# A change to a kernel

A Trainium2 kernel in Tile. Each change is traced through the code before it is run; then its result is given, and at the end why.

## The inputs

From the reference program:

~~~python
D_MODEL = 1024
BATCH = 1
SEQ = 1024
DEPTH = 2
N_MIXERS = 2
HEAD_DIM = 64
N_Q_HEADS = D_MODEL // HEAD_DIM
N_KV_HEADS = N_Q_HEADS // 4
GROUP = N_Q_HEADS // N_KV_HEADS
Q_DIM = N_Q_HEADS * HEAD_DIM
KV_DIM = N_KV_HEADS * HEAD_DIM
QKV_DIM = Q_DIM + 2 * KV_DIM
WINDOW = 128
BLOCK = 128
ROT_DIM = HEAD_DIM // 4
ROPE_THETA = 500000.0
NEG_INF = -1e30
HGRN_DK = 128
HGRN_HEADS = D_MODEL // HGRN_DK
HGRN_DV = D_MODEL // HGRN_HEADS
CHUNK = 64
D_FF = 4 * D_MODEL
NORM_EPS = 1e-5
N_ATTN_LAYERS = (DEPTH + N_MIXERS - 1) // N_MIXERS
N_HGRN_LAYERS = DEPTH // N_MIXERS
kernel_name = "hybrid_swa_sink_hgrn2_sqrelu"
_drawn_inputs = setup_inputs
def setup_inputs(seed: int = 0) -> dict:
    key = jax.random.key(seed)
    ks = jax.random.split(key, 16)
    f32 = jnp.float32
    def nrm(k, shape, scale):
        return jax.random.normal(k, shape, f32) * scale
    x = jax.random.normal(ks[0], (BATCH, SEQ, D_MODEL), f32)
    positions = jnp.broadcast_to(jnp.arange(SEQ, dtype=jnp.int32)[None, :], (BATCH, SEQ))
    return {
        "x": x,
        "positions": positions,
        "mix_norm": 1.0 + nrm(ks[1], (DEPTH, D_MODEL), 0.02),
        "mlp_norm": 1.0 + nrm(ks[2], (DEPTH, D_MODEL), 0.02),
        "final_norm": 1.0 + nrm(ks[3], (D_MODEL,), 0.02),
        "attn_w_qkv": nrm(ks[4], (N_ATTN_LAYERS, D_MODEL, QKV_DIM), D_MODEL ** -0.5),
        "attn_b_qkv": nrm(ks[5], (N_ATTN_LAYERS, QKV_DIM), 0.02),
        "attn_sinks": nrm(ks[6], (N_ATTN_LAYERS, N_Q_HEADS), 0.5),
        "attn_w_o": nrm(ks[7], (N_ATTN_LAYERS, Q_DIM, D_MODEL), Q_DIM ** -0.5),
        "hgrn_w_in": nrm(ks[8], (N_HGRN_LAYERS, D_MODEL, 4 * D_MODEL), D_MODEL ** -0.5),
        "hgrn_g_norm": 1.0 + nrm(ks[9], (N_HGRN_LAYERS, HGRN_HEADS * HGRN_DV), 0.02),
        "hgrn_w_o": nrm(ks[10], (N_HGRN_LAYERS, HGRN_HEADS * HGRN_DV, D_MODEL), D_MODEL ** -0.5),
        "hgrn_lower_bounds": nrm(ks[11], (DEPTH, HGRN_HEADS * HGRN_DK), 0.1),
        "mlp_w_up": nrm(ks[12], (DEPTH, D_MODEL, D_FF), D_MODEL ** -0.5),
        "mlp_w_down": nrm(ks[13], (DEPTH, D_FF, D_MODEL), D_FF ** -0.5),
    }
def setup_inputs(seed=0):
    import zlib
    import numpy as np
    out = dict(_drawn_inputs(seed))
    spreads = {}
    factors = {'mix_norm': 4.24,
     'final_norm': 8.943,
     'attn_sinks': 37.87,
     'hgrn_g_norm': 22.663,
     'hgrn_lower_bounds': 8.0,
     'mlp_norm': 5.717}
    for name, (base, spread) in spreads.items():
        noise = np.random.default_rng([zlib.crc32(name.encode()), seed]).standard_normal(out[name].shape)
        drawn = base * np.exp(spread * noise) if base else spread * noise
        out[name] = __import__('jax').numpy.asarray(drawn.astype(out[name].dtype))
    for name, factor in factors.items():
        out[name] = (out[name] * factor).astype(out[name].dtype)
    return out
~~~

## The kernel

This version passes the check below. Parts that the changes do not touch are left out, as marked.

~~~python
import heapq
from contextlib import ExitStack
import numpy as np
import concourse.bass as bass
import concourse.tile as tile
from concourse import mybir
from concourse.masks import make_identity
F32 = mybir.dt.float32
F32R = mybir.dt.float32r
I32 = mybir.dt.int32
AF = mybir.ActivationFunctionType
ALU = mybir.AluOpType
AX = mybir.AxisListType
P = 128
T = 1024
D = 1024
KT = D // P
NH = 2
TH = T // NH
FF = 4096
MT = FF // P
EPS = 1e-5
N_PAR = 8 * KT
NHQ = 16
NG = 4
HD = 64
ROT = 16
NBLK = T // P
BPH = NBLK // NH
NEG = -1e30
INV_FREQ = [float(v) for v in np.float32(500000.0) ** (-np.arange(0, ROT, 2, dtype=np.float32) / np.float32(ROT))]
MAGIC = 12582912.0
TWO_PI = (6.28125, 2029.0 / 2**20, 2 * np.pi - 6.28125 - 2029.0 / 2**20)
PI_DOWN = float(np.float32(3.1415925))
BUFS = {"a": 57, "t": 9, "m": 5, "x": 2, "s": 4, "sm": 8, "wr": 2, "wh": 5, "wl": 5, "p": 3, "q": 5}
CH = 64
LEVELS = 6
K_SPANS = ((-1, 3), (2, 6), (5, 8))
class View:
    def __init__(self, buf, steps=(), part=None):
        self.buf, self.steps, self.part = buf, steps, part
    def _then(self, *step):
        return View(self.buf, self.steps + (step,), self.part)
    def only(self, *parts):
        return View(self.buf, self.steps, parts)
    def __getitem__(self, key):
        return self._then("__getitem__", (key,), {})
    def bitcast(self, dt):
        return self._then("bitcast", (dt,), {})
    def unsqueeze(self, axis):
        return self._then("unsqueeze", (axis,), {})
    def to_broadcast(self, shape):
        return self._then("to_broadcast", (shape,), {})
    def rearrange(self, pattern, **kw):
        return self._then("rearrange", (pattern,), kw)
    def place(self):
        ap = self.buf.handle()
        for name, args, kw in self.steps:
            ap = getattr(ap, name)(*args, **kw)
        return ap
class Buf:
    def __init__(self, pool, bufs, shape, dtype, tag, name):
        self.pool, self.bufs, self.shape, self.dtype, self.tag, self.name = pool, bufs, shape, dtype, tag, name
        self.tile = None
        self.writer, self.readers = {}, {}
        self.uses = 0
        self.freed = 0.0
    def keys(self, part):
        return set(self.writer) | set(self.readers) if part is None else {*part, None}
    def conflicts(self, part, writes):
        for k in self.keys(part):
            if k in self.writer:
                yield self.writer[k]
            if writes:
                yield from self.readers.get(k, ())
    def note(self, op, part, writes):
        if not writes:
            for k in part or (None,):
                self.readers.setdefault(k, []).append(op)
        elif part is None:
            self.writer, self.readers = {None: op}, {}
        else:
            for k in part:
                self.writer[k], self.readers[k] = op, []
    def handle(self):
        if self.tile is None:
            self.tile = self.pool.tile(self.shape, self.dtype, tag=self.tag, name=self.name, bufs=self.bufs)
        return self.tile
def place(v):
    return v.place() if isinstance(v, View) else v
class Op:
    __slots__ = ("ways", "tail", "bufs", "first", "wait", "ready", "after", "rank", "engine")
LATENCY = 180.0
WEIGH = 1.0
LEAD = 100
EVACUATE = 100
PLAIN = 2
HK = KT // 2
class Schedule:
    def __init__(self):
        self.ops, self.tags, self.lead = [], {}, 0
    def tile(self, pool, bufs, shape, dtype, tag, name):
        return View(Buf(pool, bufs, shape, dtype, tag, name))
    def add(self, ways, outs, ins, tail=0.0):
        op = Op()
        op.ways, op.tail, op.engine = ways, tail, None
        lead = self.lead
        if any(isinstance(v, View) and v.buf.tag == "p" for v in ins):
            lead = max(lead, EVACUATE)
        op.rank, op.ready, op.after, op.first = (len(self.ops) - lead, len(self.ops)), 0.0, [], []
        before, op.bufs = set(), set()
        for views, writes in ((ins, False), (outs, True)):
            for v in views:
                if isinstance(v, View):
                    op.bufs.add(v.buf)
                    before.update(v.buf.conflicts(v.part, writes))
        for views, writes in ((ins, False), (outs, True)):
            for v in views:
                if isinstance(v, View):
                    v.buf.note(op, v.part, writes)
        before.discard(op)
        for b in op.bufs:
            if b.uses == 0:
                op.first.append(b)
                self.tags.setdefault((id(b.pool), b.tag), []).append(b)
            b.uses += 1
        op.wait = len(before) + len(op.first)
        for o in before:
            o.after.append(op)
        for b in op.first:
            b.opener = op
        self.ops.append(op)
    def order(self):
        free_at, pending, ready, done = {}, {}, {}, []
        slots, queue = {}, {}
        for key, bufs in self.tags.items():
            slots[key] = [0.0] * bufs[0].bufs
            queue[key] = list(reversed(bufs))
        def met(op, t):
            op.ready = max(op.ready, t)
            op.wait -= 1
            if op.wait == 0:
                for e in op.ways:
                    heapq.heappush(pending.setdefault(e, []), (op.ready, op.rank, op))
        def give(key):
            while queue[key] and slots[key]:
                met(queue[key].pop().opener, heapq.heappop(slots[key]))
        for op in self.ops:
            if op.wait == 0:
                for e in op.ways:
                    heapq.heappush(pending.setdefault(e, []), (0.0, op.rank, op))
        for key in self.tags:
            give(key)
        def better_elsewhere(op, e, t):
            waiting = sum(o.ways[e][1] for _, o in ready[e] if not o.engine and len(o.ways) == 1)
            for other, (_, cost) in op.ways.items():
                if other != e:
                    ahead = sum(o.ways[other][1] for r, o in ready.get(other, ()) if r < op.rank and not o.engine)
                    if max(t, free_at.get(other, 0.0)) + ahead + cost < t + op.ways[e][1] + WEIGH * waiting:
                        return True
            return False
        while True:
            best = None
            for e in set(pending) | set(ready):
                p, r = pending.setdefault(e, []), ready.setdefault(e, [])
                t = free_at.get(e, 0.0)
                while p and p[0][2].engine:
                    heapq.heappop(p)
                while r and r[0][1].engine:
                    heapq.heappop(r)
                if not r:
                    if not p:
                        continue
                    t = max(t, p[0][0])
                if best is None or t < best[0]:
                    best = (t, e)
            if best is None:
                break
            t, e = best
            p, r = pending[e], ready[e]
            while p and p[0][0] <= t:
                _, rank, op = heapq.heappop(p)
                heapq.heappush(r, (rank, op))
            left, op = [], None
            while r and op is None:
                rank, o = heapq.heappop(r)
                if o.engine:
                    continue
                if len(o.ways) > 1 and better_elsewhere(o, e, t):
                    left.append((rank, o))
                else:
                    op = o
            for x in left:
                heapq.heappush(r, x)
            if op is None:
                free_at[e] = t + 50.0
                continue
            op.engine, cost = e, op.ways[e][1]
            free_at[e] = t + cost
            end = t + cost + op.tail
            done.append(op)
            for o in op.after:
                met(o, end + (LATENCY if e not in o.ways else 0.0))
            for b in op.bufs:
                b.uses -= 1
                b.freed = max(b.freed, end)
                if b.uses == 0:
                    key = (id(b.pool), b.tag)
                    heapq.heappush(slots[key], b.freed + LATENCY)
                    give(key)
        assert len(done) == len(self.ops)
        return done
    def issue(self):
        for op in self.order():
            op.ways[op.engine][0]()
class Net:
    def __init__(self, ctx, tc, io):
        self.nc, self.io = tc.nc, io
        self.s = Schedule()
        self.n = 0
        self.x = None
        self.pool = ctx.enter_context(tc.tile_pool(name="sb", bufs=1))
        self.pp = ctx.enter_context(tc.tile_pool(name="ps", bufs=1, space=bass.MemoryType.PSUM))
        self.dram = ctx.enter_context(tc.tile_pool(name="dr", bufs=1, space=bass.MemoryType.DRAM))
        nc = self.nc
        self.par = self.const((P, N_PAR))
        self.dma(self.par, io["par"], 4 * P * N_PAR)
        self.ones = self.const((P, P))
        self.memset(self.ones, 1.0)
# ... lines 230 to 235 left out
        self.ident = self.const((P, P))
        self.op("Pool", nc.gpsimd.affine_select, [self.ident], [zero], 300,
                self.ident, zero, [[-1, P]], ALU.not_equal, 1.0, base=0, channel_multiplier=1)
    def tile(self, tag, bufs, shape, dt, pool=None):
        self.n += 1
        return self.s.tile(pool or self.pool, bufs, list(shape), dt, tag, f"{tag}{self.n}")
    def const(self, shape, dt=F32):
        return self.tile(f"c{self.n}", 1, shape, dt)
    def a(self, dt=F32, shape=(P, TH)):
        return self.tile("a", BUFS["a"], shape, dt)
    def t(self, dt=F32, shape=(P, TH), tag="t"):
        return self.tile(tag, BUFS[tag], shape, dt)
    def psum(self, tag="p"):
        return self.tile(tag, BUFS[tag], (P, TH), F32, self.pp)
    def op(self, engine, fn, outs, ins, cost, *args, tail=0.0, **kw):
        self.s.add({engine: self.call(fn, *args, **kw) + (cost,)}, outs, ins, tail)
    def call(self, fn, *args, **kw):
        def issue():
            fn(*[place(a) for a in args], **{k: place(v) for k, v in kw.items()})
        return (issue,)
    def dma(self, out, in_, nbytes):
        self.op("SP", self.nc.sync.dma_start, [out], [in_], max(650.0, nbytes / 360.0), out, in_, tail=2000.0)
    def memset(self, out, value, e="DVE"):
        self.op(e, self.engine(e).memset, [out], [], 300, out, value)
    def engine(self, e):
        return self.nc.gpsimd if e == "Pool" else self.nc.vector
    def act(self, out, in_, func, n=TH, bias=None, scale=1.0, accum=None):
        kw, cost = {}, 110 + n * 0.83
        if bias is not None:
            kw["bias"] = bias
            cost += 95
        if not isinstance(scale, float):
            cost += 95
        if accum is not None:
            kw["accum_out"] = accum
            cost += 95
        self.op("ACT", self.nc.scalar.activation, [out] + [accum] * (accum is not None), [in_, bias, scale], cost,
                out, in_, func, scale=scale, **kw)
    def copy(self, out, in_, n=TH, engines=("ACT",), psum=True):
        ways = {"ACT": self.call(self.nc.scalar.copy, out, in_) + (110 + n * 0.83,)}
        ways["DVE"] = self.call(self.nc.vector.tensor_copy, out, in_) + (70 + n * (1.04 if psum else 0.52),)
        self.s.add({e: ways[e] for e in engines}, [out], [in_])
    def tt(self, e, out, x, y, alu, n=TH):
        cost = {"DVE": 70 + n * 1.04, "Pool": 190 + n * 1.9}
        engines = ("DVE", "Pool") if e == "any" else (e,)
        ways = {e: self.call(self.engine(e).tensor_tensor, out, x, y, alu) + (cost[e],) for e in engines}
        self.s.add(ways, [out], [x, y])
    def stt(self, out, x, scalar, y, op0, op1, n=TH):
        self.op("DVE", self.nc.vector.scalar_tensor_tensor, [out], [x, scalar, y], 70 + n * 1.04,
                out, x, scalar, y, op0, op1)
    def ts(self, e, out, x, s1, s2, op0, op1=None, n=TH, psum=False):
        cost = 70 + n * (1.04 if psum else 0.52) if e == "DVE" else 190 + n * 0.8
        rest = () if op1 is None else (op1,)
        self.op(e, self.engine(e).tensor_scalar, [out], [x, s1, s2], cost, out, x, s1, s2, op0, *rest)
    def mm(self, out, lhsT, rhs, start, stop, n=TH, rate=1.0, **kw):
        self.op("PE", self.nc.tensor.matmul, [out], [lhsT, rhs], n * rate / 2.4, out, lhsT, rhs, start=start, stop=stop, **kw)
    def mm3(self, out, w, x, start, stop, n=TH, **kw):
        (wh, wl), (xh, xl) = w, x
        self.mm(out, wh, xh, start, False, n, **kw)
        self.mm(out, wh, xl, False, False, n, **kw)
        self.mm(out, wl, xh, False, stop, n, **kw)
    def transpose(self, out, in_):
        self.op("PE", self.nc.tensor.transpose, [out], [in_, self.ident], 60, out, in_, self.ident)
    def gain(self, which, kt):
        return self.par[:, which * KT + kt : which * KT + kt + 1]
    def weight(self, src, lo="any"):
        self.s.lead = LEAD
        raw = self.tile("wr", BUFS["wr"], (P, 1024), F32)
        self.dma(raw, src, 4 * P * 1024)
        hi = self.tile("wh", BUFS["wh"], (P, 1024), F32R)
        wl = self.tile("wl", BUFS["wl"], (P, 1024), F32R)
        self.copy(hi, raw, 1024, ("ACT", "DVE"), False)
        self.tt(lo, wl, raw, hi.bitcast(F32), ALU.subtract, 1024)
        self.s.lead = 0
        return hi, wl
    def split(self, src):
        hi, lo = self.a(F32R), self.a(F32R)
        self.copy(hi, src, TH, ("ACT", "DVE"), False)
        self.tt("any", lo, src, hi.bitcast(F32), ALU.subtract)
        return hi, lo
    def load_x(self, halves=range(NH)):
        self.x = self.x or [[None] * NH for _ in range(KT)]
        for hf in halves:
            for kt in range(KT):
                self.x[kt][hf] = self.a()
                self.dma(self.x[kt][hf], self.io["x"][hf, kt], 4 * P * TH)
    def sum_squares(self, tiles, n=TH):
        acc = None
        for x in tiles:
            sq = self.t()[:, :n]
            self.act(sq, x, AF.Square, n)
            if acc is not None:
                self.tt("any", acc, acc, sq, ALU.add, n)
            acc = sq if acc is None else acc
        return acc
    def token_rstd(self, acc, inner=1.0, outer=1.0, n=TH):
        ps = self.psum("q")
# ... lines 333 to 344 left out
    def spread(self, y, n=TH):
        d = self.t()
        for j in range(n // P):
            self.ts("DVE", d[:, j * P : j * P + P].only(j), self.ident, y[:, j : j + 1], None, ALU.mult, None, P)
        r = self.psum("q")[:, :n]
        self.mm(r, self.ones, d[:, :n], True, True, n, 4)
        return r
    def rstd(self, acc, inner=1.0, outer=1.0, n=TH):
        return self.spread(self.token_rstd(acc, inner, outer, n), n)
    def norm(self, which, hf):
        h = []
        r = self.rstd(self.sum_squares([self.x[kt][hf] for kt in range(KT)]))
        for kt in range(KT):
            y = self.t()
            self.stt(y, self.x[kt][hf], self.gain(which, kt), r, ALU.mult, ALU.mult)
            h.append(self.split(y))
        return h
    def scaled(self, which, hf):
        h = []
        for kt in range(KT):
            x, gain = self.x[kt][hf], self.gain(which, kt)
            hi, lo = self.a(F32R), self.a(F32R)
            self.act(hi, x, AF.Copy, scale=gain)
            self.stt(lo, x, gain, hi.bitcast(F32), ALU.mult, ALU.subtract)
            h.append((hi, lo))
        return h, self.token_rstd(self.sum_squares([self.x[kt][hf] for kt in range(KT)]))
    def square_relu(self, m, hf, c, psum):
        r = self.t()
        if psum:
            self.act(r, c, AF.Relu)
            self.stt(r, c, 0.0, r, ALU.max, ALU.mult)
        else:
            self.stt(r, c, 0.0, c, ALU.max, ALU.mult)
        self.hid[m, hf] = self.tile(f"d{self.n}", 1, (P, TH), F32, self.dram)
        self.dma(self.hid[m, hf], r, 4 * P * TH)
    def up(self, m, hf, b):
        if m not in self.w_up:
            self.w_up[m] = self.weight(self.io["up"][self.layer, m])
        hi, lo = self.w_up[m]
        ps = self.psum()
        for kt in range(KT):
            c = slice(kt * P, kt * P + P)
            self.mm3(ps, (hi[:, c], lo[:, c]), b[kt // HK, hf][kt % HK], kt == 0, kt == KT - 1)
        self.square_relu(m, hf, ps, True)
    def mlp_start(self, layer):
        self.layer, self.w_up, self.hid, self.b = layer, {}, {}, {}
        h = self.norm(2 + layer, 0)
        self.spill(0)
        self.b[0, 0], self.b[1, 0] = h[:HK], h[HK:]
    def combine(self):
        b = self.b
        h = self.norm(2 + self.layer, 1)
        self.spill(1)
        b[0, 1], b[1, 1] = h[:HK], h[HK:]
    def combos(self):
        b = self.b
        t = [[] for _ in range(4)]
        for j in range(HK):
            q = {}
            for at in ((0, 1), (0, 0), (1, 1), (1, 0)):
                q[at] = self.t()
                hi, lo = b[at][j]
                self.tt("any", q[at], hi.bitcast(F32), lo.bitcast(F32), ALU.add)
            t1, t2, t3, t4 = (self.t() for _ in range(4))
            self.tt("any", t1, q[0, 1], q[0, 0], ALU.subtract)
            self.tt("any", t2, q[1, 1], t1, ALU.subtract)
            self.tt("any", t3, q[1, 1], q[0, 1], ALU.subtract)
            self.tt("any", t4, q[1, 0], t2, ALU.subtract)
            for k, z in enumerate((t1, t2, t3, t4)):
                t[k].append(self.split(z))
        return t
    def pair(self, m, t):
        raw = [self.tile("wr", BUFS["wr"], (P, 1024), F32) for _ in range(2)]
        self.s.lead = LEAD
        for r, i in zip(raw, (m, m + MT // 2)):
            self.dma(r, self.io["up"][self.layer, i], 4 * P * 1024)
        a = {(i, k): raw[i][:, k * TH : k * TH + TH] for i in range(2) for k in range(2)}
        s1, s2, s3, s4 = (self.t(tag="m")[:, :TH] for _ in range(4))
        self.tt("any", s1, a[1, 0], a[1, 1], ALU.add)
        self.tt("any", s2, s1, a[0, 0], ALU.subtract)
        self.tt("any", s3, a[0, 0], a[1, 0], ALU.subtract)
        self.tt("any", s4, a[0, 1], s2, ALU.subtract)
        w = []
        for x, y in ((a[0, 0], s1), (a[0, 1], s2), (s4, s3), (a[1, 1], None)):
            hi, lo = (self.tile(tag, BUFS[tag], (P, 1024), F32R) for tag in ("wh", "wl"))
            for k, z in enumerate((x, y)):
                if z is not None:
                    c = slice(k * TH, k * TH + TH)
                    h, l = hi[:, c].only(k), lo[:, c].only(k)
                    self.copy(h, z, TH, ("ACT", "DVE"), False)
                    self.tt("any", l, z, h.bitcast(F32), ALU.subtract)
                    w.append((h, l))
        self.s.lead = 0
        a11, ws1, a12, ws2, ws4, ws3, a22 = w
        b = self.b
        def product(ps, w, x, start, stop):
            for j in range(HK):
                c = slice(j * P, j * P + P)
                more = {} if start else {"skip_group_check": True}
                self.mm3(ps, (w[0][:, c], w[1][:, c]), x[j], start and j == 0, stop and j == HK - 1, **more)
        def read(ps):
            z = self.t()
            self.copy(z, ps)
            return z
        main, side, own = self.psum("q"), self.psum("q"), self.psum()
        product(main, a11, b[0, 0], True, True)
        u1 = read(main)
        product(side, ws1, t[0], True, True)
        p5 = read(side)
        product(own, a12, b[1, 0], True, True)
        product(main, ws2, t[1], False, True)
        u2 = read(main)
        product(side, ws4, b[1, 1], False, True)
        product(main, ws3, t[2], False, True)
        u3 = read(main)
        product(main, a22, t[3], False, True)
        self.tt("DVE", u1, own, u1, ALU.add)
        self.square_relu(m, 0, u1, False)
        self.tt("DVE", u2, side, u2, ALU.add)
        self.square_relu(m, 1, u2, False)
        self.tt("any", p5, p5, u3, ALU.add)
        self.square_relu(m + MT // 2, 1, p5, False)
        self.square_relu(m + MT // 2, 0, main, True)
    def mlp(self, cuts):
        plain = [m + i for m in range(PLAIN) for i in (0, MT // 2)]
        for hf in range(NH):
            for m in plain:
                self.up(m, hf, self.b)
            if not hf:
                self.combine()
        t = self.combos()
        for m in range(PLAIN, MT // 2):
            self.pair(m, t)
        NB = MT // 4
        for blk in range(NB):
            ks = [2 * blk + i + j for i in range(2) for j in (0, MT // 2)]
            h = {}
            for hf in range(NH):
                for k in ks:
                    z = self.t()
                    self.dma(z, self.hid[k, hf], 4 * P * TH)
                    h[k, hf] = self.split(z)
            if blk < NB - 1:
                for mp in range(KT // 2):
                    w = self.weight(self.io["down"][self.layer, blk, mp])
                    for hf in range(NH):
                        for i in range(2):
                            self.down(2 * mp + i, hf, w, i, [h[k, hf] for k in ks], slice(0, TH), blk == 0)
                continue
            ws = [self.weight(self.io["down"][self.layer, blk, mp]) for mp in range(KT // 2)]
            for hf in range(NH):
                for tokens in cuts[hf]:
                    for m in range(KT):
                        self.down(m, hf, ws[m // 2], m % 2, [h[k, hf] for k in ks], tokens, False)
                    yield hf, tokens
    def down(self, m, hf, w, i, h, tokens, first):
        n = tokens.stop - tokens.start
        ps = self.psum()[:, :n]
        for k, (xh, xl) in enumerate(h):
            c = slice((4 * i + k) * P, (4 * i + k + 1) * P)
            self.mm3(ps, (w[0][:, c], w[1][:, c]), (xh[:, tokens], xl[:, tokens]), k == 0, k == len(h) - 1, n)
        x = self.x[m][hf]
        if first:
            x = self.t(tag="x")
            self.dma(x, self.x[m][hf], 4 * P * TH)
            self.x[m][hf] = self.a()
        self.tt("DVE", self.x[m][hf][:, tokens].only(tokens.start), ps, x[:, tokens].only(tokens.start), ALU.add, n)
    def rope_tables(self):
        shape = (P, NBLK, ROT // 2)
        pos = self.const((P, NBLK), I32)
        self.dma(pos, self.io["pos"], 4 * P * NBLK)
        posf = self.const((P, NBLK))
        self.op("DVE", self.nc.vector.tensor_copy, [posf], [pos], 100, posf, pos)
        ang = self.const(shape)
        for j, f in enumerate(INV_FREQ):
            self.ts("DVE", ang[:, :, j], posf, f, None, ALU.mult, None, NBLK)
        self.trig = []
        for shift in (0.25, 0.0):
            turns, r = self.const(shape), self.const(shape)
            n = NBLK * ROT // 2
            self.ts("DVE", turns, ang, float(0.5 / np.pi), shift, ALU.mult, ALU.add, n)
            self.ts("DVE", turns, turns, MAGIC, MAGIC, ALU.add, ALU.subtract, n)
            self.stt(r, turns, -TWO_PI[0], ang, ALU.mult, ALU.add, n)
            self.stt(r, turns, -TWO_PI[1], r, ALU.mult, ALU.add, n)
            self.stt(r, turns, -TWO_PI[2], r, ALU.mult, ALU.add, n)
            if shift:
                self.ts("DVE", r, r, float(np.pi / 2), None, ALU.add, None, n)
            self.ts("DVE", r, r, PI_DOWN, -PI_DOWN, ALU.min, ALU.max, n)
            self.act(r, r, AF.Sin, n)
            self.trig.append(r)
    def attention_constants(self):
        self.rope_tables()
        self.sink = self.const((P, NHQ))
        self.dma(self.sink, self.io["sinks"].partition_broadcast(P), 4 * P * NHQ)
        self.bias = []
        for cg in range(3):
            b = self.a()
            self.dma(b, self.io["bqkv"][cg].partition_broadcast(P), 4 * P * TH)
            self.bias.append(b)
        diff = self.const((P, P), I32)
        self.op("Pool", self.nc.gpsimd.iota, [diff], [], 300, diff, pattern=[[1, P]], base=0, channel_multiplier=-1)
        self.prev_mask = self.const((P, P), I32)
        self.ts("DVE", self.prev_mask, diff, 0, None, ALU.is_gt, None, P)
# ... lines 548 to 552 left out
    def rope(self, x, heads, n):
        half = ROT // 2
        v = x.rearrange("p (h d) -> p h d", d=HD)[:, :, :ROT].rearrange("p h (a r) -> p h a r", a=2)
        prod = []
        for tab in self.trig:
            y = self.t(F32, (P, 8, 2, half), "s")[:, :heads]
            tb = tab[:, n].unsqueeze(1).unsqueeze(1).to_broadcast([P, heads, 2, half])
            self.tt("any", y, v, tb, ALU.mult, heads * ROT)
            prod.append(y)
        yc, ys = prod
        self.tt("any", v[:, :, 0], yc[:, :, 0], ys[:, :, 1], ALU.subtract, heads * half)
        self.tt("any", v[:, :, 1], yc[:, :, 1], ys[:, :, 0], ALU.add, heads * half)
    def k_tiles(self, i):
        if self.ks[i] is None:
            self.ks[i] = [self.a(F32R) for _ in range(NG)]
            self.kl[i] = [self.a(F32R) for _ in range(NG // 2)]
            if K_SPANS[i][0] < 0:
                for z in self.ks[i] + self.kl[i]:
                    self.memset(z[:, :P].bitcast(F32).only(-1), 0.0, "Pool")
        return self.ks[i], self.kl[i]
    def rows(self, g):
        lo, hi = slice(0, HD), slice(HD, P)
        return (hi, lo) if g % 2 else (lo, hi)
    def qkv(self, hf, h, r):
        for cg in range(3):
            w = [self.weight(self.io["wqkv"][cg, c]) for c in range(4)]
            for n in range(hf * BPH, hf * BPH + BPH):
                tok = slice((n % BPH) * P, (n % BPH) * P + P)
# ... lines 581 to 594 left out
    def keys_values(self, n, ps, r):
        W = NG * HD
# ... lines 597 to 606 left out
        for i, (first, end) in enumerate(K_SPANS):
# ... lines 608 to 643 left out
        r, _ = self.rows(g)
        ks, kl = self.ks[i][g].only(n - 1, n), self.kl[i][g // 2].only(n - 1, n)
# ... lines 646 to 659 left out
        self.op("DVE", self.nc.vector.tensor_reduce, [mx], [m], 610, mx, m[:, :, : P + 1], AX.X, ALU.max, negate=True)
# ... lines 661 to 668 left out
        parts = []
        for mask, first in ((self.own_t, 0), (self.prev_t, 1)):
# ... lines 671 to 681 left out
    def o_proj(self, hf, out):
        a = [self.split(out[g, j]) for g in range(NG) for j in range(2)]
        for m in range(KT):
# ... lines 685 to 693 left out
            yield
    def attention(self, layer):
        self.v, self.ks, self.kl = [], [None] * 3, [None] * 3
        self.q = [[None] * 2 for _ in range(NBLK)]
# ... lines 698 to 777 left out
    def recurrence(self, hf, e, gates, v, y, total):
# ... lines 779 to 785 left out
        tot, at = f, 0
        for lg in range(-1, LEVELS):
            H = 1 << max(lg, 0)
# ... lines 789 to 811 left out
        tot, at = self.double(CH, q, k, tot, tots, at)
# ... lines 813 to 823 left out
        before = [self.state[e] if hf else None]
# ... lines 825 to 841 left out
        else:
            total.append(self.a())
            self.ts("Pool", total[0], sq, 1.0, None, ALU.mult)
        self.stt(g, o, self.gain(5, e), g, ALU.mult, ALU.mult)
        y.append(self.split(g))
    def double(self, H, q, k, tot, tots, at):
        n = TH // (2 * H)
        qv, kv = (z.rearrange("p (n a h) -> p n a h", a=2, h=H) for z in (q, k))
        tv = tot.rearrange("p (n a) -> p n a", a=2)
        first, second = (tv[:, :, a : a + 1].to_broadcast([P, n, H]) for a in range(2))
        self.tt("any", qv[:, :, 1], qv[:, :, 1], first, ALU.mult, TH // 2)
        self.tt("any", kv[:, :, 0], kv[:, :, 0], second, ALU.mult, TH // 2)
        new = tots[:, at : at + n].only(H)
        self.tt("DVE", new, tv[:, :, 0], tv[:, :, 1], ALU.mult, n)
        return new, at + n
    def hgrn_out(self, hf, y, total):
        r = self.t()
        self.copy(r, self.rstd(total[0], 0.25, 0.25))
        for m in range(KT):
            hi, lo = self.weight(self.io["wg"][m])
            x = self.t(tag="x")
            self.dma(x, self.x[m][hf], 4 * P * TH)
            ps = self.psum()
            for kt in range(KT):
                c = slice(kt * P, kt * P + P)
                self.mm3(ps, (hi[:, c], lo[:, c]), y[kt], kt == 0, kt == KT - 1)
            z = self.t()
            self.tt("DVE", z, ps, r, ALU.mult)
            self.x[m][hf] = self.a()
            self.tt("any", self.x[m][hf], x, z, ALU.add)
    def spill(self, hf):
        for kt in range(KT):
            x, self.x[kt][hf] = self.x[kt][hf], self.tile(f"d{self.n}", 1, (P, TH), F32, self.dram)
            self.dma(self.x[kt][hf], x, 4 * P * TH)
    def hgrn(self, layer, h0):
        self.hgrn_constants()
        h = [h0, None]
        self.spill(0)
        ys = []
        for hf in range(NH):
            v = self.i_proj(h[hf])
            if not hf:
                h[1] = self.norm(layer, 1)
                self.spill(1)
            y, total = [], []
            for e in range(KT):
                self.recurrence(hf, e, self.gates(e, h[hf]), v, y, total)
            ys.append((y, total))
        self.hgrn_out(0, *ys[0])
        self.mlp_start(layer)
        self.hgrn_out(1, *ys[1])
    def final(self, hf, tokens=slice(0, TH)):
        n = tokens.stop - tokens.start
        xs = [self.x[kt][hf][:, tokens].only(tokens.start) for kt in range(KT)]
        r = self.rstd(self.sum_squares(xs, n), n=n)
        for kt in range(KT):
            y = self.t()[:, :n]
            self.stt(y, xs[kt], self.gain(4, kt), r, ALU.mult, ALU.mult, n)
            self.dma(self.io["out"][hf, kt, :, tokens], y, 4 * P * n)
def run(pieces):
    for _ in pieces:
        pass
def interleave(main, other, n_main, n_other):
    done = 0
    for k, _ in enumerate(main):
        while done * n_main < (k + 1) * n_other and next(other, run) is not run:
            done += 1
    run(other)
def layout(i):
    f = np.ascontiguousarray
    col = lambda v: v.reshape(-1, P).T
    par = np.concatenate(
        [col(i["mix_norm"]), col(i["mlp_norm"]), col(i["final_norm"]), col(i["hgrn_g_norm"])], axis=1
    )
    win = i["hgrn_w_in"][0].reshape(D, 4, D)
    lb = i["hgrn_lower_bounds"]
    bq, wq = i["attn_b_qkv"][0], i["attn_w_qkv"][0]
    heads = np.arange(D).reshape(2, 2, 4, HD).transpose(0, 2, 1, 3).ravel()
    cols = np.concatenate([np.arange(D, D + 2 * NG * HD), heads])
    rows = [
        (4 * g + 2 * r + j) * HD + d for g in range(NG) for j in range(2) for r in range(2) for d in range(HD)
    ]
    wo = i["attn_w_o"][0][np.array(rows)]
    return {
        "x": f(i["x"][0].reshape(NH, TH, KT, P).transpose(0, 2, 3, 1)),
        "par": f(np.concatenate([par, col(lb)], axis=1)),
        "pos": f(i["positions"][0].reshape(NBLK, P).T),
        "sinks": f(i["attn_sinks"][0]),
        "bqkv": f(bq[cols].reshape(3, TH)),
        "wqkv": f(wq[:, cols].reshape(4, 2, P, 3, TH).transpose(3, 0, 2, 1, 4).reshape(3, 4, P, 2 * TH)),
        "wo": f(wo.reshape(KT, P, KT, P).transpose(2, 1, 0, 3).reshape(KT, P, KT * P)),
        "win": f(win[:, [0, 1, 3]].reshape(KT, P, 3, KT, P).transpose(2, 3, 1, 0, 4).reshape(3, KT, P, D)),
        "wi": f(win[:, 2].reshape(4, 2, P, 2, TH).transpose(3, 0, 2, 1, 4).reshape(2, 4, P, 2 * TH)),
        "wg": f(i["hgrn_w_o"][0].reshape(KT, P, KT, P).transpose(2, 1, 0, 3).reshape(KT, P, D)),
        "up": f(i["mlp_w_up"].reshape(2, KT, P, MT, P).transpose(0, 3, 2, 1, 4).reshape(2, MT, P, KT * P)),
        "down": f(
            i["mlp_w_down"].reshape(2, 2, MT // 4, 2, P, KT // 2, 2, P)
            .transpose(0, 2, 5, 4, 6, 3, 1, 7)
            .reshape(2, MT // 4, KT // 2, P, 8 * P)
        ),
    }
def build(arrays, phases):
    import concourse.bacc as bacc
    nc = bacc.Bacc("TRN2", target_bir_lowering=False, num_devices=1)
    io = {
        k: nc.dram_tensor(f"in_{k}", a.shape, mybir.dt.from_np(a.dtype), kind="ExternalInput").ap()
        for k, a in arrays.items()
    }
    io["out"] = nc.dram_tensor("out", (NH, KT, P, TH), F32, kind="ExternalOutput").ap()
    with tile.TileContext(nc) as tc, ExitStack() as ctx:
        net = Net(ctx, tc, io)
        phases(net)
        net.s.issue()
    return nc
def network(net):
    whole, cut = [slice(0, TH)], [slice(0, TH // 2), slice(TH // 2, TH)]
    h = None
    net.attention(0)
    for hf, _ in net.mlp([whole, whole]):
        h = h or net.norm(1, 0)
    net.hgrn(1, h)
    for hf, tokens in net.mlp([whole, cut]):
        net.final(hf, tokens)
def kernel(**inputs):
    from concourse.bass_utils import run_bass_kernel_spmd
    arrays = layout({k: np.asarray(v) for k, v in inputs.items()})
    nc = build(arrays, network)
    r = run_bass_kernel_spmd(nc, [{f"in_{k}": a for k, a in arrays.items()}], core_ids=[0])
    out = r.results[0]["out"]
    return np.ascontiguousarray(out.transpose(0, 3, 1, 2)).reshape(1, T, D)
~~~

## The check

Each version is built for the chip and then run in the instruction-level simulator with its race detector on. The run must end, and the outputs must be finite and agree with the reference within bounds. A version can fail by a data race, a semaphore race, a deadlock, NaN or inf, wrong values, a read of memory that it has not written, or a refusal by the build. The simulator fills memory that was never written with NaN and refuses most reads of bytes that still belong to an earlier tile. Tile gives a tile its slot at its first write; tiles of one tag take their slots in the order in which the code first writes them, while other ready work may be reordered; a deadlock over slots is found when the kernel is built.

## Change 1, to the kernel above

~~~diff
--- before.py
+++ after.py
@@ -84,7 +84,8 @@
                 self.writer[k], self.readers[k] = op, []
     def handle(self):
         if self.tile is None:
-            self.tile = self.pool.tile(self.shape, self.dtype, tag=self.tag, name=self.name, bufs=self.bufs)
+            tag = f"{self.tag}_{self.slot}"
+            self.tile = self.pool.tile(self.shape, self.dtype, tag=tag, name=self.name, bufs=1)
         return self.tile
 def place(v):
     return v.place() if isinstance(v, View) else v
@@ -134,7 +135,7 @@
         free_at, pending, ready, done = {}, {}, {}, []
         slots, queue = {}, {}
         for key, bufs in self.tags.items():
-            slots[key] = [0.0] * bufs[0].bufs
+            slots[key] = [(0.0, k) for k in range(bufs[0].bufs)]
             queue[key] = list(reversed(bufs))
         def met(op, t):
             op.ready = max(op.ready, t)
@@ -144,7 +145,9 @@
                     heapq.heappush(pending.setdefault(e, []), (op.ready, op.rank, op))
         def give(key):
             while queue[key] and slots[key]:
-                met(queue[key].pop().opener, heapq.heappop(slots[key]))
+                b = queue[key].pop()
+                t, b.slot = heapq.heappop(slots[key])
+                met(b.opener, t)
         for op in self.ops:
             if op.wait == 0:
                 for e in op.ways:
@@ -206,7 +209,7 @@
                 b.freed = max(b.freed, end)
                 if b.uses == 0:
                     key = (id(b.pool), b.tag)
-                    heapq.heappush(slots[key], b.freed + LATENCY)
+                    heapq.heappush(slots[key], (b.freed + LATENCY, b.slot))
                     give(key)
         assert len(done) == len(self.ops)
         return done
@@ -475,40 +478,116 @@
         t = self.combos()
         for m in range(PLAIN, MT // 2):
             self.pair(m, t)
-        NB = MT // 4
-        for blk in range(NB):
-            ks = [2 * blk + i + j for i in range(2) for j in (0, MT // 2)]
-            h = {}
-            for hf in range(NH):
-                for k in ks:
+        last = MT // 2 - 2
+        stagger(self.down_pairs(last), 3)
+        h = {}
+        for hf in range(NH):
+            for p in (last, last + 1):
+                for k in range(2):
                     z = self.t()
-                    self.dma(z, self.hid[k, hf], 4 * P * TH)
-                    h[k, hf] = self.split(z)
-            if blk < NB - 1:
-                for mp in range(KT // 2):
-                    w = self.weight(self.io["down"][self.layer, blk, mp])
-                    for hf in range(NH):
-                        for i in range(2):
-                            self.down(2 * mp + i, hf, w, i, [h[k, hf] for k in ks], slice(0, TH), blk == 0)
-                continue
-            ws = [self.weight(self.io["down"][self.layer, blk, mp]) for mp in range(KT // 2)]
-            for hf in range(NH):
-                for tokens in cuts[hf]:
-                    for m in range(KT):
-                        self.down(m, hf, ws[m // 2], m % 2, [h[k, hf] for k in ks], tokens, False)
-                    yield hf, tokens
-    def down(self, m, hf, w, i, h, tokens, first):
+                    self.dma(z, self.hid[p + k * MT // 2, hf], 4 * P * TH)
+                    h[k, hf, p - last] = self.split(z)
+        ws = [self.weight(self.io["down"][self.layer, mp, :, last * TH :]) for mp in range(HK)]
+        for hf in range(NH):
+            for tokens in cuts[hf]:
+                for m in range(KT):
+                    self.down(m, hf, ws[m % HK], m // HK, h, tokens)
+                yield hf, tokens
+    def down_pairs(self, n):
+        x = {}
+        for p in range(n):
+            x[p] = self.quarters(p)
+            for m in range(HK):
+                if (m < HK // 2) == p % 2:
+                    yield self.down_pair(m, x, range(max(p - 1, 0), p + 1), p < 2)
+        for m in range(HK // 2, HK):
+            yield self.down_pair(m, x, range(n - 1, n), False)
+    def quarters(self, p):
+        q = {}
+        for at in ((0, 0), (0, 1), (1, 1), (1, 0)):
+            q[at] = self.t()
+            self.dma(q[at], self.hid[p + at[0] * MT // 2, at[1]], 4 * P * TH)
+        t1, t2, t3, t4 = (self.t() for _ in range(4))
+        x = {1: self.split(q[0, 0])}
+        self.tt("any", t1, q[0, 1], q[0, 0], ALU.subtract)
+        x[5] = self.split(t1)
+        x[2] = self.split(q[1, 0])
+        self.tt("any", t2, q[1, 1], t1, ALU.subtract)
+        x[6] = self.split(t2)
+        self.tt("any", t3, q[1, 1], q[0, 1], ALU.subtract)
+        x[7] = self.split(t3)
+        x[3] = self.split(q[1, 1])
+        self.tt("any", t4, q[1, 0], t2, ALU.subtract)
+        x[4] = self.split(t4)
+        return x
+    def down_pair(self, m, x, ps, first):
+        n = len(ps)
+        Q = n * P
+        self.s.lead = LEAD
+        raw = self.tile("wr", BUFS["wr"], (P, 1024), F32)[:, : 4 * Q]
+        self.dma(raw, self.io["down"][self.layer, m, :, ps[0] * TH : ps[-1] * TH + TH], 16 * P * Q)
+        raw = raw.rearrange("r (p a c) -> r p a c", a=4, c=P)
+        a11, a12, a22, a21 = (raw[:, :, k] for k in range(4))
+        sa, sb = (self.t(tag="m")[:, : 2 * Q].rearrange("r (s p c) -> r s p c", s=2, c=P) for _ in range(2))
+        s1, s2, s3, s4 = (z[:, k].only(k) for z in (sa, sb) for k in range(2))
+        self.tt("any", s1, a21, a22, ALU.add, Q)
+        self.tt("any", s2, s1, a11, ALU.subtract, Q)
+        self.tt("any", s3, a11, a21, ALU.subtract, Q)
+        self.tt("any", s4, a12, s2, ALU.subtract, Q)
+        w = {}
+        for names in ((1, 2, 4), (5, 6, 7, 3)):
+            hi, lo = (self.tile(tag, BUFS[tag], (P, 1024), F32R) for tag in ("wh", "wl"))
+            if len(names) == 3:
+                parts = [(raw[:, :, :3], *(z[:, : 3 * Q].rearrange("r (p a c) -> r p a c", a=3, c=P) for z in (hi, lo)))]
+                for a, name in enumerate(names):
+                    w[name] = [[z[:, (3 * p + a) * P : (3 * p + a + 1) * P].only(0) for z in (hi, lo)] for p in range(n)]
+            else:
+                parts = [(z, *(y[:, 2 * Q * k : 2 * Q * k + 2 * Q].rearrange("r (s p c) -> r s p c", s=2, c=P) for y in (hi, lo)))
+                         for k, z in enumerate((sa, sb))]
+                for a, name in enumerate(names):
+                    w[name] = [[z[:, (n * a + p) * P : (n * a + p + 1) * P].only(a // 2) for z in (hi, lo)] for p in range(n)]
+            for k, (z, h, l) in enumerate(parts):
+                size = (3 if len(names) == 3 else 2) * Q
+                self.copy(h.only(k), z, size, ("ACT", "DVE"), False)
+                self.tt("any", l.only(k), z, h.only(k).bitcast(F32), ALU.subtract, size)
+        self.s.lead = 0
+        if first:
+            for i in (m, m + HK):
+                for hf in range(NH):
+                    z, self.x[i][hf] = self.x[i][hf], self.a()
+                    self.dma(self.x[i][hf], z, 4 * P * TH)
+        def product(out, name, start, *to):
+            more = {} if start else {"skip_group_check": True}
+            for k, p in enumerate(ps):
+                self.mm3(out, w[name][k], x[p][name], start and k == 0, k == n - 1, **more)
+            self.s.lead = EVACUATE
+            for i, hf in to:
+                y = self.x[m + i * HK][hf]
+                self.tt("DVE", y, out, y, ALU.add)
+            self.s.lead = 0
+        main, side, own = self.psum("q"), self.psum("q"), self.psum()
+        for bank, name, start, to in (
+            (main, 1, True, [(0, 0)]),
+            (side, 5, True, [(1, 1)]),
+            (main, 6, False, [(0, 1)]),
+            (own, 2, True, [(0, 0)]),
+            (main, 7, False, [(1, 1)]),
+            (side, 3, False, [(0, 1)]),
+            (main, 4, False, [(1, 0)]),
+        ):
+            product(bank, name, start, *to)
+            yield
+    def down(self, m, hf, w, i, h, tokens):
         n = tokens.stop - tokens.start
-        ps = self.psum()[:, :n]
-        for k, (xh, xl) in enumerate(h):
-            c = slice((4 * i + k) * P, (4 * i + k + 1) * P)
-            self.mm3(ps, (w[0][:, c], w[1][:, c]), (xh[:, tokens], xl[:, tokens]), k == 0, k == len(h) - 1, n)
-        x = self.x[m][hf]
-        if first:
-            x = self.t(tag="x")
-            self.dma(x, self.x[m][hf], 4 * P * TH)
-            self.x[m][hf] = self.a()
-        self.tt("DVE", self.x[m][hf][:, tokens].only(tokens.start), ps, x[:, tokens].only(tokens.start), ALU.add, n)
+        out = self.psum()[:, :n]
+        quarter = {(0, 0): 0, (0, 1): 1, (1, 1): 2, (1, 0): 3}
+        ks = [(k, p) for p in range(2) for k in range(2)]
+        for k, p in ks:
+            c = slice((4 * p + quarter[i, k]) * P, (4 * p + quarter[i, k] + 1) * P)
+            xh, xl = h[k, hf, p]
+            self.mm3(out, (w[0][:, c], w[1][:, c]), (xh[:, tokens], xl[:, tokens]), (k, p) == ks[0], (k, p) == ks[-1], n)
+        x = self.x[m][hf][:, tokens].only(tokens.start)
+        self.tt("DVE", x, out, x, ALU.add, n)
     def rope_tables(self):
         shape = (P, NBLK, ROT // 2)
         pos = self.const((P, NBLK), I32)
@@ -907,6 +986,15 @@
         while done * n_main < (k + 1) * n_other and next(other, run) is not run:
             done += 1
     run(other)
+def stagger(units, n):
+    before = iter(())
+    for unit in units:
+        for _ in range(n):
+            next(before, None)
+            next(unit, None)
+        run(before)
+        before = unit
+    run(before)
 def layout(i):
     f = np.ascontiguousarray
     col = lambda v: v.reshape(-1, P).T
@@ -935,9 +1023,10 @@
         "wg": f(i["hgrn_w_o"][0].reshape(KT, P, KT, P).transpose(2, 1, 0, 3).reshape(KT, P, D)),
         "up": f(i["mlp_w_up"].reshape(2, KT, P, MT, P).transpose(0, 3, 2, 1, 4).reshape(2, MT, P, KT * P)),
         "down": f(
-            i["mlp_w_down"].reshape(2, 2, MT // 4, 2, P, KT // 2, 2, P)
-            .transpose(0, 2, 5, 4, 6, 3, 1, 7)
-            .reshape(2, MT // 4, KT // 2, P, 8 * P)
+            i["mlp_w_down"].reshape(2, 2, MT // 2, P, 2, HK, P)
+            .transpose(0, 5, 3, 2, 4, 1, 6)
+            .reshape(2, HK, P, MT // 2, 4, P)[:, :, :, :, [0, 1, 3, 2]]
+            .reshape(2, HK, P, MT // 2 * TH)
         ),
     }
 def build(arrays, phases):
@@ -951,7 +1040,8 @@
     with tile.TileContext(nc) as tc, ExitStack() as ctx:
         net = Net(ctx, tc, io)
         phases(net)
-        net.s.issue()
+        with tc.manual_schedule():
+            net.s.issue()
     return nc
 def network(net):
     whole, cut = [slice(0, TH)], [slice(0, TH // 2), slice(TH // 2, TH)]
~~~

### Trace

**1. The diff, hunk by hunk.**
- `Buf.handle`: each tile's tag becomes `f"{self.tag}_{self.slot}"` with `bufs=1`. All pools are touched.
- `order`: the slot heap holds `(time, index)`, `give` stores `b.slot`, and release pushes the index back.
- `mlp`: the down projection becomes seven-product pairs for p = 0..13, then a plain tail for p = 14, 15. Tags touched: a, t, m, wr, wh, wl, p, q.
- `down`: adds in place into x and loses its `first` branch.
- `stagger`: interleaves two units, three products at a time.
- `layout`: new "down" array of shape (2, 4, 128, 8192).
- `build`: issue runs inside `tc.manual_schedule()`.

**2. Slots.** Can `handle` run before `slot` exists? Every buffer of an op enters `op.first` at its first use, and `op.wait` counts it. Only `give` reduces that count, after `t, b.slot = heapq.heappop(slots[key])`. So the opener cannot be issued unslotted. Can two live tiles share `a_7`? Index 7 is pushed back only at `b.uses == 0`, after the last user has been appended to `done`. The next opener therefore follows every user in issue order. Tags such as `c5_0`, `s_0` and `sm_0` stay distinct. Slot count is unchanged: 57 a, 9 t, and 3 + 5 PSUM banks. Space does not grow.

**3. Manual schedule.** The printed lines do not define this method. Every op names its engine, and `done` appends an op only after its predecessors and slot releases. In that order each dependency points backwards, so in-order queues cannot form a cycle. Tile still derives the semaphores from accesses.

**4. Weight layout.** Reshape gives (layer, a, p, r, i, m, c). Transpose (0,5,3,2,4,1,6) gives (layer, m, r, p, i, a, c). Quarters 2i+a reordered `[0, 1, 3, 2]` are (0,0), (0,1), (1,1), (1,0), matching `a11, a12, a22, a21 = (raw[:, :, k] for k in range(4))`. A row holds 16·4·128 = 8192. The k tile is 16a+p, as in `self.hid[p + at[0] * MT // 2, at[1]]` (precedence: at·32//2 = 16·at). The output tile is 4i+m, matching `self.x[m + i * HK][hf]`.

**5. Algebra.** With B the hidden quarters: t1 = B12−B11, t2 = B22−t1, t3 = B22−B12, t4 = B21−t2; s1 = A21+A22, s2 = s1−A11, s3 = A11−A21, s4 = A12−s2. Names pair as 1: A11·B11, 2: A12·B21, 3: s4·B22, 4: A22·t4, 5: s1·t1, 6: s2·t2, 7: s3·t3.
- C11 gets P1 and then P2 (own). Right.
- C12 gets main after 6, P1+P6, and side after 3, P5+P3. Right.
- C22 gets side P5 and main P1+P6+P7. Right.
- C21 gets main P1+P6+P7+P4, where t4 is negated relative to the usual form, so the plus sign is right.

**6. Coverage of p.** `(m < HK // 2) == p % 2`: p=0 gives m=2,3 over {0}; p=1 gives m=0,1 over {0,1}; p=2 gives m=2,3 over {1,2}; p=12 gives m=2,3 over {11,12}; p=13 gives m=0,1 over {12,13}. The trailing loop gives m=2,3 over {13}. Each m covers 0..13 once. `p < 2` makes exactly the first visit load x: four tiles per m, sixteen in all. The source is DRAM because `mlp_start` and `combine` spilled both halves.

**7. Operand slices.** For n=2, Q=256 and raw is 1024 wide; the DMA takes 2·512 columns. For names 1, 2, 4 the rearranged offset is (3p+a)·128, the same as the slice. For 5, 6, 7, 3: part k starts at 2Qk, inside it s·n·128+p·128; slice (n·a+p)·128 agrees, and `only(a // 2)` matches `h.only(k)`. For n=1 the widths halve to 512, 384 and 512. All these operands are in SBUF, so Pool may take the subtractions; partitions come from dim 0. The PSUM adds use "DVE", with only one PSUM input.

**8. PSUM accumulation.** Does continuing after a stopped read lose the sum? The first product has start only on its first matmul; later ones pass start False. The Trainium skill's PSUM page says the stop flag has no effect and that a synchronised read mid-group is allowed, while start clears one bank's bits. main, side and own are separate whole-bank tiles, so staggered units cannot clear each other's bits. The WAR edge from the DVE read to the next matmul follows from `conflicts` on the whole buffer, and Tile serializes the same bank.

**9. Slot deadlock.** Slots go out in first-use order, so the earliest unfinished op stalls only if program order itself holds more live tiles than slots. `stagger` runs unit u's products 1–3, then 4–6 interleaved with u+1, then the seventh.
- wh/wl: two per unit, two units, 4 of 5.
- q: main and side for two units, 4 of 5. p: own opens and closes in product four, 1 of 3.
- m: two per unit, all read before its first product, 2 of 5. wr: one of 2.
- t in `quarters`: four q, then t1, with q[0,0] dead soon after; at most about six of 9, and `down_pair` holds no t.

**10. Tag a, the tight one.** At `quarters(p)`, p ≥ 2, the second unit of p−1 has done names 1, 5, 6. Live: x 16, x[p−1] 7·2 = 14, and x[p−2] names 2, 7, 3, 4, so 8. The new set adds 14: total 52 of 57. Tiles b and the combos are dead by then, since `pair` uses them last. In the tail: x 16, h 16, then after half 0 the layer-0 `norm` adds 16 while 8 of h are gone: 40. It fits.

**11. Tail.** `last * TH` = 7168, and 7168..8192 is 1024 columns, `weight`'s width. p=14 is index 0 and p=15 is index 1; `quarter[i, k]` matches the layout. Four matmul triples run from `ks[0]` to `ks[-1]`. The in-place x parts 0 and 256 follow a whole write under key None, which `keys` includes. `final` reads with the same parts. Halves and cuts yield as before.

**12. Lead and generators.** `self.s.lead` returns to 0 before each yield, and only ranks change. Dictionary `x` is shared, but its entries are filled before the unit that reads them is yielded.

**13. Precision.** The sums keep fp32 high/low splits with fp32 accumulation; `pair` already uses the same scheme for the up projection. Added cancellation is moderate, though the bound is not given.

**14. Weighing.** Parts of attention and recurrence are left out; their allocations still go through the altered `handle`, and nothing printed conflicts. The riskiest new access is the weight slice read under `only(a // 2)`, closed by the offset equality with `h.only(k)`; next is reuse of one-buffer slots, closed by the push at `b.uses == 0`. No fault was found. The forecast is a pass, with rounding and the unseen schedule mode as residual risk.

Verdict before the run: it passes the check (chance of passing: 87 in 100).

### Result

The version deadlocked.

~~~text
DeadlockException: Deadlock detected!
Tile wh969_3805 (needed by I-3806, InstTensorCopy from kernel.py::257) is waiting for a slot of tag 'wh_0' of pool 'sb' (bufs=1); all of that tag's slots are held by wh816_3642.
Tile wh971_3811 (needed by I-3812, InstTensorCopy from kernel.py::257) is waiting for a slot of tag 'wh_1' of pool 'sb' (bufs=1); all of that tag's slots are held by wh822_3677.
Tile p836_3882 (needed by I-3883, InstMatmult from kernel.py::257) is waiting for a slot of tag 'p_1' of pool 'ps' (bufs=1); all of that tag's slots are held by p818_3770.
If the tiles on a line above must be live at the same time, raise bufs= for their tag or give some of them another tag.
  line 1058, in kernel: nc = build(arrays, network)
  line 1040, in build: with tile.TileContext(nc) as tc, ExitStack() as ctx:
~~~

## Trying a fix

The DVE or ACT copies that open wh969 and wh971 wait for wh_0 and wh_1, held by wh816 and wh822; the matmul I-3883 that opens p836 waits for p_1, held by p818. By the name counter, wh816 and wh822 are plain `up` weights, which both halves read, p818 and p836 are first-half sums of `up`, and wh969 and wh971 likely belong to the first `pair`. `tag = f"{self.tag}_{self.slot}"` with `bufs=1` ties every tile to one predecessor picked by the cost model, and `tc.manual_schedule()` lets no later ready work pass. Copies in front of the reader of p818, and p836 in front of remaining readers of the weights, would close the ring. A repair must supply interchangeable slots and an issue that can pass a blocked instruction, as the passing kernel has; the seven-product down projection and `stagger` stay.

~~~diff
--- before.py
+++ after.py
@@ -85,6 +85,5 @@
     def handle(self):
         if self.tile is None:
-            tag = f"{self.tag}_{self.slot}"
-            self.tile = self.pool.tile(self.shape, self.dtype, tag=tag, name=self.name, bufs=1)
+            self.tile = self.pool.tile(self.shape, self.dtype, tag=self.tag, name=self.name, bufs=self.bufs)
         return self.tile
 def place(v):
@@ -1041,6 +1040,5 @@
         net = Net(ctx, tc, io)
         phases(net)
-        with tc.manual_schedule():
-            net.s.issue()
+        net.s.issue()
     return nc
 def network(net):
~~~

Any free slot of the tag now serves the next tile, and Tile may pass a blocked instruction with ready work, as in the version that passed. Slot totals stay 57 a, 9 t and 3 + 5 PSUM banks. The down projection was never reached by the failed build, so a slot shortage or a rounding fault there may still show; its counts and algebra, recounted, hold. That leaves a pass as the likelier end. Chance of passing: 77 in 100.

The patched version passed the check.

The run confirms that the version without fixed slots and manual order passes; it was not run on a chip. The patch cures the fault for the check and gives up the slot plan and the fixed issue order. Neither hunk was tested alone, and `op.wait` in `add` still lets non-openers go early. That wh969 and wh971 belong to `pair` rests partly on left-out lines. "never reached by the failed build" is too strong: `net.s.issue()` had issued every op, the down projection included, and only Tile's ordering stopped short. "A repair must supply interchangeable slots and an issue that can pass a blocked instruction" is false as well: by the code, making every first user of a tile's parts wait for the slot's release would be another repair.

## Why change 1 failed

`add` makes a buffer's first op its `opener`, and only that op waits for the slot: `op.wait = len(before) + len(op.first)`. A writer of another part does not depend on it, because `keys` returns `{*part, None}`. In `pair`, `h, l = hi[:, c].only(k), lo[:, c].only(k)` lets the k = 1 copy enter `done` while the opener still waits. `order` finishes before `issue` runs, so `slot` is set by then and `handle` raises nothing: it asks for that one slot ahead of the holder's last readers. That is how the remaining readers named in the try come to lie behind the copies.

The rule comes from the code and the message: under fixed slots and a manual order, every user of a tile must follow the slot's release. Likely the shared tag and Tile's own reordering protected the same `pair` lines before the change, and they protect them in the patched version too.

On a chip. The build stops while the instructions are being ordered, so no program exists and nothing reaches a chip.

The trace in hindsight. Step 2 went wrong. "The next opener therefore follows every user in issue order" is true, but it was taken to cover all users of the next tile. Nothing checked that the other users follow their own opener.

Step 3 repeated the error: "`done` appends an op only after its predecessors and slot releases" holds, as to slots, only for openers and the ops that depend on them, so its claim that in-order queues cannot form a cycle fell with it.

Step 9 counted slots for the new units, but never followed the unchanged `pair` under the new fixed slots. Its opening claim, that the earliest unfinished op "stalls only if program order itself holds more live tiles than slots", is false for in-order queues in which a non-opener stands ahead of the readers that free its slot. The s1 copy into part 1 needs s1, not the a11 copy that opens the tile. In `down_pair`, s4 likewise does not depend on s3, the opener of `sb`. Tracing either pair of writers against `op.wait` would have shown the gap before the run. Step 14 carried the error into its weighing: the push at `b.uses == 0` holds back only the next tile's opener. The patched version leaves this gap in `add`, where Tile's own slots and order make it harmless to the check.

To carry over. When a change binds tiles to fixed slots under a manual order, check that every op that can touch a tile first, including writers of independent parts, waits for the slot's release, and not only the first op in program order.
